# A change to a kernel

A Trainium2 kernel in raw Bass. Each change is traced through the code before it is run; then its result is given, and at the end why.

## The inputs

From the reference program:

~~~python
D_MODEL = 1024
BATCH = 1
SEQ = 512
DEPTH = 1
CHUNK = 64
N_MIXERS = 3
N_LAYERS_A = len(range(0, DEPTH, N_MIXERS))
N_LAYERS_B = len(range(1, DEPTH, N_MIXERS))
N_LAYERS_C = len(range(2, DEPTH, N_MIXERS))
RMS_EPS = 1e-6
D_FF = 4 * D_MODEL
CONV_W = 4
GDN_DK = 128
GDN_DV = 128
GDN_HEADS = D_MODEL // GDN_DK
GDN_QK = GDN_HEADS * GDN_DK
GDN_V = GDN_HEADS * GDN_DV
GDN_CONV_CH = 2 * GDN_QK + GDN_V
GDN_IN = GDN_CONV_CH + GDN_V + 2 * GDN_HEADS
S5_GROUP = 16
S5_GROUPS = D_MODEL // S5_GROUP
S5_STATE = 64
M2_INNER = 2 * D_MODEL
M2_HEAD_DIM = 64
M2_HEADS = M2_INNER // M2_HEAD_DIM
M2_GROUPS = 8
M2_HPG = M2_HEADS // M2_GROUPS
M2_STATE = 128
M2_BC = M2_GROUPS * M2_STATE
M2_CONV_CH = M2_INNER + 2 * M2_BC
M2_IN = M2_INNER + M2_CONV_CH + M2_HEADS
HEAD_DIM = 64
CONV_HEADS = 4
ATTN_HEADS = 8
SGU_HEADS = 4
CONV_W_2 = CONV_HEADS * HEAD_DIM
ATTN_W = ATTN_HEADS * HEAD_DIM
SGU_W = SGU_HEADS * HEAD_DIM
D_MIX = CONV_W_2 + ATTN_W + SGU_W
CONV_WIDTH = 3
def setup_inputs(seed=0):
    out = dict(first_inputs(seed))
    for name, value in second_inputs(seed + 1).items():
        if name != "x":
            out[name + "_2"] = value
    return out
def setup_inputs(seed=0):
    import zlib
    import numpy as np
    out = dict(_drawn_inputs(seed))
    spreads = {}
    factors = {'norm_mlp_g': 2.73,
     'gdn_o_norm_g': 3.709,
     'q_norm_g_2': 5.472,
     'k_norm_g_2': 7.43,
     'sgu_norm_g_2': 6.456,
     'sgu_b_2': 4.743,
     'norm3_g_2': 35.703}
    for name, (base, spread) in spreads.items():
        noise = np.random.default_rng([zlib.crc32(name.encode()), seed]).standard_normal(out[name].shape)
        drawn = base * np.exp(spread * noise) if base else spread * noise
        out[name] = __import__('jax').numpy.asarray(drawn.astype(out[name].dtype))
    for name, factor in factors.items():
        out[name] = (out[name] * factor).astype(out[name].dtype)
    return out
~~~

## The kernel

This version passes the check below. Parts that the changes do not touch are left out, as marked.

~~~python
from contextlib import ExitStack
import numpy as np
import concourse.bass as bass
from concourse import mybir
ACT = mybir.ActivationFunctionType
ALU = mybir.AluOpType
F32 = mybir.dt.float32
F32R = mybir.dt.float32r
BF16 = mybir.dt.bfloat16
P = 128
T = 512
D = 1024
KT = D // P
H = 8
C = T // P
EPS = 1e-6
LEVELS = 7
FF_GROUPS = 4
PAIRS = 4
TAPS = 4
HD = 64
TAPS2 = 3
LN_EXP = "natural_log_exp_and_others"
NEG = -1e30
U_OUT1 = 4 * H
U_FF1 = U_OUT1 + KT
U_PLE = U_FF1 + 16 * FF_GROUPS
U_ATT = U_PLE + 2
U_CONV = U_ATT + 4 * PAIRS
U_OUT2 = U_CONV + 6
U_FF2 = U_OUT2 + KT
U_GATE = U_FF2 + 16 * FF_GROUPS
U_END = U_GATE + KT
PC = {}
# ... lines 35 to 40 left out
NPAR = _n
ZAT = ((0, 0, 0), (1, 0, T), (2, 0, 2 * T), (1, 3 * P, T + 3 * P))
ZBANK = ((0, T), (T, T), (2 * T, 2 * P))
ZW = 2 * T + 2 * P
CST = 1280
class Unit:
    def __init__(self, const, reg=0, per=0):
        if isinstance(reg, int):
            const, reg, per = const + reg * per, 0, 0
        assert per % 4 == 0
        self.const, self.reg, self.per = const, reg, per
    def plus(self, n):
        return Unit(self.const + n, self.reg, self.per)
    def number(self, n=0):
        return self.const + n if self.per == 0 else self.reg * self.per + (self.const + n)
    def half(self, n=0):
        return self.const // 2 + n if self.per == 0 else self.reg * (self.per // 2) + (self.const // 2 + n)
    def known_below(self, n):
        return self.per == 0 and self.const < n
def build(nc, a, out):
    ctx = ExitStack()
    with ctx:
        def sb(name, shape, dt=F32):
            return ctx.enter_context(nc.sbuf_tensor(name, shape, dt))
        def bank(name):
            return ctx.enter_context(nc.psum_tensor(name, [P, T], F32))
        def sem(name):
            return ctx.enter_context(nc.semaphore(name))
# ... lines 69 to 80 left out
        def W(n, m=1):
            return work[:, n * T:(n + m) * T]
        def ch(ap, c):
            return ap[:, c * P:(c + 1) * P]
        def c3(ap):
            return ap.rearrange("p (c t) -> p c t", c=C)
        def ch5(ap, n):
            return ap[:, n * T:(n + 1) * T]
        def over_chunks(m):
            return m.unsqueeze(1).broadcast_to([P, C, P])
        def pc(name, n=0):
            lo = {"fn_g": NPAR, "q_g8": NPAR + KT}.get(name) or PC[name][0]
            return par[:, lo + n:lo + n + 1]
# ... lines 94 to 98 left out
        S = W(28)[:, 0:P]
# ... lines 100 to 107 left out
        proj = nc.dram_tensor("proj", (P, KT, T), F32, kind="Internal").ap()
        rows = nc.dram_tensor("rows", (2, C, H, P), F32, kind="Internal").ap()
        s_par, s_x, s_cst, s_wab = sem("params_in"), [sem(f"x_in{n}") for n in range(4)], sem("const_in"), sem("wab_in")
        w_in = [sem(f"weights_in{n}") for n in range(2)]
        hi_done, lo_done, unit_done = sem("hi_done"), sem("lo_done"), sem("unit_done")
        evac = [sem(f"acc_evacuated{n}") for n in range(2)]
        sqs, accs_t, rs_mm, lnd, rst = sem("squares"), sem("sq_sums"), sem("rstd_mm"), sem("ln_done"), sem("rstd_ready")
        hn_done, xh_done, xl_done = sem("hn_done"), sem("xh_done"), sem("xl_done")
        g_act, g_dve, g_pe, g_dma = sem("gate_act"), sem("gate_dve"), sem("gate_pe"), sem("gate_rows_out")
        rows_in, cur_done, conv_st = sem("rows_in"), sem("cur_done"), sem("conv_steps")
        silu_d, ksq_d, kss_mm, kln, krs, kqn = (sem("silu_done"), sem("kq_squared"), sem("kq_sums"), sem("kq_ln"),
# ... lines 119 to 170 left out
        def exists(u):
            return u.per != 0 or u.const < U_END
        def load_unit(sp, n, b):
            if not isinstance(n, int) or n >= 2:
                sp.wait_ge(lo_done, n - 1)
            sp.dma_start(raw[b][:].unsqueeze(1), a["weights"][:, bass.ds(n, 1), :]).then_inc(w_in[b], 16)
        def load_units(sp, first, last):
            with sp.Fori(first // 2, last // 2) as n:
                for b in range(2):
                    load_unit(sp, n * 2 + b, b)
        def split_hi(act, u):
            act.wait_ge(w_in[u.const % 2], u.half(1) * 16)
            if not u.known_below(4):
                act.wait_ge(unit_done, u.number(-3))
            nc.scalar.activation(wh[u.const % 4][:], raw[u.const % 2][:], ACT.Copy).then_inc(hi_done, 1)
        def split_lo(dve, u):
            dve.wait_ge(hi_done, u.number(1))
            if not u.known_below(4):
                dve.wait_ge(unit_done, u.number(-3))
            nc.vector.tensor_tensor(wl[u.const % 4][:], raw[u.const % 2][:], wh[u.const % 4][:].bitcast(F32),
                                    ALU.subtract).then_inc(lo_done, 1)
# ... lines 192 to 208 left out
        def run_unit(pe, u, mh, ml, gate=None, order=range(KT), freed=None):
            for _ in unit_steps(pe, u, mh, ml, gate, order, freed):
                pass
# ... lines 212 to 240 left out
        def pe_gate_steps(pe):
            def mm():
                pe.wait_ge(g_dve, 1)
                for k in range(KT):
                    hi, lo = wh[3][:, k * 16:(k + 1) * 16], wl[3][:, k * 16:(k + 1) * 16]
                    nc.tensor.matmul(ps[1][0:16, :], hi, yh[:, k, :], start=(k == 0), stop=False)
                    nc.tensor.matmul(ps[1][0:16, :], hi, yl[:, k, :], start=False, stop=False)
                    last = nc.tensor.matmul(ps[1][0:16, :], lo, yh[:, k, :], start=False, stop=(k == KT - 1))
                last.then_inc(g_pe, 1)
            def tr():
                pe.wait_ge(g_dve, 2)
                for c in range(C):
                    last = nc.tensor.transpose(ps[2][:, c * 16:(c + 1) * 16], ch(W(22), c)[0:16, :], ident[0:16, 0:16])
                last.then_inc(g_pe, 1)
            def cum():
                pe.wait_ge(g_dve, 5)
                nc.tensor.matmul(ps[3][:, 0:32], tri, small[:, 96:128], start=True, stop=True)
                nc.tensor.matmul(ps[3][:, 32:64], ones, small[:, 96:128], start=True, stop=True).then_inc(g_pe, 1)
            def row():
                pe.wait_ge(g_dve, 8)
                nc.tensor.transpose(ps[4][0:64, 0:P], tabs[:, 0:64], ident).then_inc(g_pe, 1)
            return [mm, tr, cum, row]
        def pe_head_steps(pe, i):
# ... lines 264 to 280 left out
            def level1():
                pe.wait_ge(m0_d, i)
                if not isinstance(i, int) or i > 1:
                    pe.wait_ge(oln, b)
                for c in range(C):
                    last = nc.tensor.transpose(ch(ps[4], c), ch(Mb[0], c), ident)
                last.then_inc(l1_d, 1)
            def x(n):
                def step():
                    pe.wait_ge(m_d, b * 6 + n)
                    pe.wait_ge(t_d, b * 6 + n)
                    for c in range(C):
                        last = nc.tensor.matmul(ch(ps[0], c), ch(Mb[n % 2], c), ch(Ti, c), start=True, stop=True)
                    last.then_inc(x_d, 1)
                return step
# ... lines 296 to 310 left out
            def w():
                pe.wait_ge(tt_d, i * LEVELS)
                for c in range(C):
                    last = nc.tensor.matmul(ch(ps[1], c), ch(kb, c), ch(TT, c), start=True, stop=True)
                last.then_inc(w_d, 1)
# ... lines 316 to 332 left out
            def os(c):
                def step():
                    pe.wait_ge(vn_d, b * 4 + c + 1)
                    if c < C - 1:
                        nc.tensor.matmul(ps[4][:, 0:P], ch(kd, c), ch(vn, c), start=True, stop=True).then_inc(su_d, 1)
                    if c == 0 and (not isinstance(i, int) or i > 1):
                        pe.wait_ge(o1_d, b)
                    last = nc.tensor.matmul(ch(ps[5], c), ch(vn, c), ch(qkd, c), start=(c == 0), stop=True)
                    if c == C - 1:
                        last.then_inc(o_d, 1)
                return step
            def norm():
                pe.wait_ge(osq_d, i)
                nc.tensor.matmul(ps[4][:], ones, osq, start=True, stop=True).then_inc(oss_d, 1)
            return ([first, level1] + [s for n in range(1, 7) for s in (x(n), tx(n))]
                    + [w] + [s for c in range(C) for s in (v(c), os(c))] + [norm])
        def pe_kq_norm(pe, i, n):
            if n == 0 and (not isinstance(i, int) or i > 0):
                pe.wait_ge(nw_d, i)
                pe.wait_ge(tt_d, i * LEVELS)
            pe.wait_ge(ksq_d, i * 2 + n + 1)
            nc.tensor.matmul(ps[1 + n][:], ones, (sk, sq)[n], start=True, stop=True).then_inc(kss_mm, 1)
        FILL = [4, 2, 2, 1, 2, 1, 2, 1, 2, 1, 2, 1, 2, 1, 0, 1, 1, 0, 1, 0, 1, 0, 2, 2]
        KQ_AT = {18: 0, 19: 1}
        assert sum(FILL) == 4 * KT
        LAST_FILL = [3, 2, 1, 0, 1, 0, 1, 0, 1, 0, 1, 0, 1, 1, 0, 0, 0, 0, 0, 0, 0, 0, 1, 1]
        assert sum(LAST_FILL) == 2 * (KT - 1)
        def pe_out_steps(pe):
# ... lines 361 to 374 left out
            yield
        def pe_gdn(pe, i, head, project, out_steps=None):
            def units():
                for n in range(4):
                    if not head:
                        yield from unit_steps(pe, Unit(n), yh, yl, x_gate if n == 0 else None)
                    else:
                        if n == 0 and isinstance(i, int):
                            pe.wait_ge(xl_done, KT)
                        yield from unit_steps(pe, Unit(n, i, 4), xh, xl)
            todo = units()
            def x_gate(k):
                pe.wait_ge(x_lo, k + 1)
            if head:
                for at, step in enumerate(pe_head_steps(pe, i)):
                    step()
# ... lines 391 to 421 left out
                    def gate(k):
                        pe.wait_ge(xl_done, x0 + k + 1)
# ... lines 424 to 431 left out
                    def gate(k):
                        pe.wait_ge(yl_done, hid_count(base, g) + k + 1)
                run_unit(pe, u, yh, yl, gate, freed=freed if n == KT - 1 else None)
        def hid_count(base, g):
            return (0 if base == U_FF1 else FF_GROUPS * KT) + g * KT
        def rstd_mm(pe, sums):
            pe.wait_ge(accs_t, sums)
            nc.tensor.matmul(ps[0][:], ones, accb, start=True, stop=True).then_inc(rs_mm, 1)
# ... lines 440 to 445 left out
            def vtok():
                u = Unit(U_ATT - 4 + 2, i, 4)
                pe.wait_ge(evac[u.const % 2], u.half(1))
                pe.wait_ge(qk_ln, i * 2)
                for c in range(C):
                    last = nc.tensor.transpose(ch(ps[4], c), ch(vr, c), ident)
                last.then_inc(vt_mm, 1)
            def scores(n):
                rows_ = slice(HD * n, HD * (n + 1))
                def step():
                    if n == 0:
                        pe.wait_ge(qk_n, i * 2)
                    if n > 0 or past:
                        pe.wait_ge(aw_d, b * 2 + n)
                    for kb, (z, at, _) in enumerate(ZAT):
                        nc.tensor.matmul(ps[z][:, at:at + T - kb * P], ch(kn, kb)[rows_, :], qn[rows_, kb * P:],
                                         start=(kb < 3), stop=False, skip_group_check=True)
                    for kb, (z, at, _) in enumerate(ZAT):
                        last = nc.tensor.matmul(ps[z][:, at:at + P], ident, negm, start=False, stop=False,
                                                skip_group_check=True)
                    last.then_inc(z_d, 1)
                return step
            def suffix(n):
                def step():
                    pe.wait_ge(sp_d, b * 2 + n + 1)
                    for kb, (z, at, _) in enumerate(ZAT):
                        for k2 in range(kb, C):
                            at2, w2 = ZAT[k2][2], T - k2 * P
                            last = nc.tensor.matmul(ps[z][:, at + (k2 - kb) * P:at + T - kb * P],
                                                    ntri if k2 == kb else nones, spz[:, at2:at2 + w2],
                                                    start=False, stop=(k2 == C - 1), skip_group_check=True)
                    last.then_inc(lw_d, 1)
                return step
            def attend(n):
                def step():
                    pe.wait_ge(aw_d, b * 2 + n + 1)
                    if n == 0:
                        pe.wait_ge(vt_d, i)
                        if past:
                            pe.wait_ge(al_d, b)
                    for kb, (_, _, at) in enumerate(ZAT):
                        last = nc.tensor.matmul(ps[3][HD * n:HD * (n + 1), kb * P:], ch(vt, kb)[:, HD * n:HD * (n + 1)],
                                                aw[:, at:at + T - kb * P], start=(kb == 0), stop=(kb == C - 1))
                    last.then_inc(av_d, 1)
                return step
            return [vtok, scores(0), suffix(0), attend(0), scores(1), suffix(1), attend(1)]
        def pe_qk_sum(pe, i, n):
            pe.wait_ge(qk_sq, i * 2 + n + 1)
            if not isinstance(i, int) or i > 0:
                pe.wait_ge(qk_ln, i * 2)
                pe.wait_ge(vt_d, i)
            nc.tensor.matmul(ps[5 - n][:], blk, (qs, ks)[n], start=True, stop=True).then_inc(qk_sum, 1)
# ... lines 498 to 511 left out
        ATT_FILL = [0, 8, 4, 0, 8, 4, 8]
        def pe_att(pe, i, head, project):
            normed = not (isinstance(i, int) and i == PAIRS)
            if not head:
                pe.wait_ge(s_cst, 32)
                def gate(k):
                    pe.wait_ge(xl_done, 2 * KT + k + 1)
# ... lines 519 to 531 left out
            def units():
                for n in range(4):
                    yield from unit_steps(pe, Unit(U_ATT + n, i, 4), xh, xl)
            todo, done = units(), 0
            for at, step in enumerate(pe_pair_steps(pe, i)):
                step()
                for _ in range(ATT_FILL[at]):
                    next(todo)
                    done += 1
                    if normed and done in (16, 24):
                        pe_qk_sum(pe, i, done // 8 - 2)
            for _ in todo:
# ... lines 544 to 569 left out
        def mixed_gate(k):
            if k < 2:
                nc.tensor.wait_ge(y_lo, (1, 4)[k])
            elif k == 2:
                nc.tensor.wait_ge(al_d, PAIRS)
            elif k >= 6:
                nc.tensor.wait_ge(y_lo, k - 4)
        def pe_final(pe):
            for n in range(KT):
                def gate(k):
                    pe.wait_ge(xl_done, 4 * KT + k + 1)
                run_unit(pe, Unit(U_GATE + n), xh, xl, gate if n == 0 else None)
                if n == 0:
                    rstd_mm(pe, 4 * KT)
# ... lines 584 to 618 left out
        def act_rstd(act, n, src, dst, scale, bias=0.0):
            act.wait_ge(rs_mm, n)
            nc.scalar.activation(dst, src, ACT.Ln, scale=scale, bias=EPS).then_inc(lnd, 1)
            act.wait_ge(lnd, n)
            nc.scalar.activation(dst, dst, ACT.Exp, scale=-0.5).then_inc(rst, 1)
        def act_silu(act, i, n, buf):
            nc.scalar.activation(buf, buf, ACT.Silu).then_inc(silu_d, 1)
        def act_gate_steps(act):
            def s1():
                act.wait_ge(g_dve, 4)
                nc.scalar.activation(small[:, 64:96], small[:, 0:32], ACT.Abs).then_inc(g_act, 1)
                act.wait_ge(g_act, 2)
                nc.scalar.activation(small[:, 64:96], small[:, 64:96], ACT.Exp, scale=-1.0).then_inc(g_act, 1)
                act.wait_ge(g_act, 3)
                nc.scalar.activation(small[:, 64:96], small[:, 64:96], ACT.Ln, bias=1.0).then_inc(g_act, 1)
                nc.scalar.activation(small[:, 128:160], small[:, 32:64], ACT.Exp, scale=-1.0).then_inc(g_act, 1)
                nc.scalar.activation(small[:, 160:168], par[:, PC["a_log"][0]:PC["a_log"][1]], ACT.Exp).then_inc(g_act, 1)
            def s2():
                act.wait_ge(g_dve, 8)
                nc.scalar.activation(tabs[:, 64:96], tabs[:, 0:32], ACT.Exp).then_inc(g_act, 1)
                nc.scalar.activation(tabs[:, 96:160], tabs[:, 96:160], ACT.Exp).then_inc(g_act, 1)
            def s3():
                act.wait_ge(g_dve, 10)
                act.dma_start(rows.rearrange("s c h t -> (s c h) t"), W(23)[0:64, 0:P]).then_inc(g_dma, 16)
            return s1, s2, s3
        def act_rows(act, i):
            for s, dst in ((0, grow), (1, brow)):
                src = rows[s][:, bass.ds(i, 1), :].rearrange("c a t -> (c a) t").partition_broadcast(P)
                act.dma_start(c3(dst), src).then_inc(rows_in, 16)
        def act_gdn(act, i, head, project):
            b = i - 1
            nonfirst = not isinstance(i, int) or i > 0
            def xcopy(n):
                act.wait_ge(x_d, b * 6 + n)
                if n > 1 or not isinstance(i, int) or i > 1:
                    act.wait_ge(xt_d, b * 6 + n - 1)
                nc.scalar.activation(Xs, ps[0][:], ACT.Copy).then_inc(xs_d, 1)
            def take(n, split=True):
                u = Unit(n, i, 4)
                if split:
                    split_hi(act, u.plus(2))
                act.wait_ge(unit_done, u.number(1))
                if n < 3:
                    if n > 0 or nonfirst:
                        act.wait_ge(conv_st, i * 12 + 4 * n)
                    else:
                        act.wait_ge(zp, 1)
                    nc.scalar.activation(xpad[:, 3:3 + T], acc[u.const % 2][:], ACT.Copy).then_inc(evac[u.const % 2], 1)
                else:
                    nc.scalar.activation(graw, acc[u.const % 2][:], ACT.Copy).then_inc(evac[u.const % 2], 1)
            def normed(first, last):
                for k in range(first, last):
                    act.wait_ge(xr_d, k + 1)
                    nc.scalar.activation(xh[:, k, :], W(11 + k), ACT.Copy, scale=pc("mix_g", k)).then_inc(xh_done, 1)
            if head:
                act.wait_ge(darg_d, i)
                nc.scalar.activation(dec, dec, ACT.Exp).then_inc(dec_d, 1)
                split_hi(act, Unit(1, i, 4))
                if not isinstance(i, int) or i > 1:
                    act.wait_ge(unit_done, Unit(-1, i, 4).number(1))
                    nc.scalar.activation(graw, acc[1][:], ACT.Copy).then_inc(evac[1], 1)
                if not isinstance(i, int) or i > 1:
                    act.wait_ge(qd_d, b)
                act.wait_ge(rows_in, i * 32)
                nc.scalar.activation(eg, grow, ACT.Exp).then_inc(eg_d, 1)
                xcopy(1)
                if project:
                    take(0)
                xcopy(2)
                xcopy(3)
                if project:
                    take(1)
                xcopy(4)
                xcopy(5)
                if project:
                    split_hi(act, Unit(4, i, 4))
                xcopy(6)
                if project:
                    take(2, split=False)
                    act.wait_ge(lt_d, i)
                    act.wait_ge(eg_d, i)
                    act_rows(act, i)
            else:
                s1, s2, s3 = act_gate_steps(act)
                split_hi(act, Unit(2))
                normed(0, 3)
                s1()
                split_hi(act, Unit(3))
                s2()
                split_hi(act, Unit(4))
                normed(3, KT)
                s3()
            if project:
                if head:
                    act_nw(act, i)
                    act_gs(act, i)
                act.wait_ge(conv_st, i * 12 + 4)
                nc.scalar.activation(kc, kc, ACT.Silu).then_inc(silu_d, 1)
                act.wait_ge(conv_st, i * 12 + 8)
                nc.scalar.activation(qc, qc, ACT.Silu).then_inc(silu_d, 1)
                act.wait_ge(silu_d, i * 4 + 2)
                nc.scalar.activation(sk, kc, ACT.Square).then_inc(ksq_d, 1)
                nc.scalar.activation(sq, qc, ACT.Square).then_inc(ksq_d, 1)
                act.wait_ge(conv_st, i * 12 + 12)
                nc.scalar.activation(vc, vc, ACT.Silu).then_inc(silu_d, 1)
            else:
                act_nw(act, i)
                act_gs(act, i)
            act.preload_act_table_set(LN_EXP)
            if project:
                for n, buf in enumerate((sk, sq)):
                    act.wait_ge(kss_mm, i * 2 + n + 1)
                    nc.scalar.activation(buf, ps[1 + n][:], ACT.Ln, bias=EPS).then_inc(kln, 1)
                for n, buf in enumerate((sk, sq)):
                    act.wait_ge(kln, i * 2 + n + 1)
                    nc.scalar.activation(buf, buf, ACT.Exp, scale=-0.5).then_inc(krs, 1)
                if not head:
                    act.wait_ge(g_dma, 16)
                    act_rows(act, i)
            if head:
                act.wait_ge(o_d, i)
                nc.scalar.activation(osq, ps[5][:], ACT.Square).then_inc(osq_d, 1)
                act.wait_ge(oss_d, i)
                nc.scalar.activation(osq, ps[4][:], ACT.Ln, scale=1.0 / P, bias=EPS).then_inc(oln, 1)
                act.wait_ge(oln, i)
                nc.scalar.activation(osq, osq, ACT.Exp, scale=-0.5).then_inc(ors, 1)
        def act_nw(act, i):
            act.wait_ge(w_d, i)
            nc.scalar.activation(nw, ps[1][:], ACT.Copy, scale=-1.0).then_inc(nw_d, 1)
        def act_gs(act, i):
            if not isinstance(i, int) or i > 1:
                act.wait_ge(yb_d, i - 1)
            act.wait_ge(evac[1], i * 2)
            nc.scalar.activation(gs, graw, ACT.Silu).then_inc(silu_d, 1)
        act_nrm = [KT]
        def act_norm_tile(act, m, b, half, gname):
            n = act_nrm[0]
            act_nrm[0] += 1
            act.wait_ge(evac[b], half)
            nc.scalar.activation(xh[:, m, :], h[:, m, :], ACT.Copy, scale=pc(gname, m)).then_inc(xh_done, 1)
            if n > KT:
                act.wait_ge(accs_t, n - KT)
            nc.scalar.activation(W(26), h[:, m, :], ACT.Square).then_inc(sqs, 1)
            if gname == "fn_g":
                if m > 0:
                    act.wait_ge(sums2, m)
                nc.scalar.activation(sq2, h[:, m, :], ACT.Square, scale=pc("fin_g", m)).then_inc(sqs2, 1)
        def act_mlp(act, base, g, first, last, gname):
            for n in range(KT):
                u = Unit(base + n, g, 16)
                split_hi(act, u.plus(2))
                if first and n == 0:
                    act_rstd(act, 2 if base == U_FF1 else 3, ps[0][:], rstd, 1.0 / D)
                cnt = hid_count(base, g) + n
                act.wait_ge(evac[u.const % 2], u.half(1))
                if not isinstance(cnt, int) or cnt > 0:
                    act.wait_ge(yl_done, cnt)
                nc.scalar.activation(hs, hr, ACT.Square).then_inc(hid_sq, 1)
                act.wait_ge(hid_sq, cnt + 1)
                nc.scalar.activation(yh[:, n, :], hs, ACT.Copy).then_inc(hid_h, 1)
            for n in range(KT):
                u = Unit(base + KT + n, g, 16)
                if exists(u.plus(2)):
                    split_hi(act, u.plus(2))
                if last and base == U_FF1 and n == KT - 1:
                    act.wait_ge(p_in, 16)
                    act.wait_ge(y_free, 1)
                    nc.scalar.activation(ph, praw, ACT.Copy).then_inc(p_hi, 1)
                if last:
                    act_norm_tile(act, n, u.const % 2, u.half(1), gname)
        hr, hs = W(24), W(25)
        def act_rsqrt(act, buf, src, scale, summed, summed_n, ln_sem, rs_sem, n):
            act.wait_ge(summed, summed_n)
            nc.scalar.activation(buf, src, ACT.Ln, scale=scale, bias=EPS).then_inc(ln_sem, 1)
            act.wait_ge(ln_sem, n)
            nc.scalar.activation(buf, buf, ACT.Exp, scale=-0.5).then_inc(rs_sem, 1)
        def act_proj(act, n):
            u = U_PLE + n
            split_hi(act, Unit(u + 2))
            if n == 1:
                act.wait_ge(p_lo, 1)
# ... lines 800 to 807 left out
            act.dma_start(proj[:, 4 * n:4 * n + 4, :], stage[n].rearrange("p (k t) -> p k t", t=T)).then_inc(pp_out[n], 16)
        def act_att(act, i, head, project):
            b = i - 1
            past = not isinstance(i, int) or i > 1
            normed = not (isinstance(i, int) and i == PAIRS)
            def hi(n):
                split_hi(act, Unit(U_ATT + n + 2, i, 4))
            def soft(n):
                act.wait_ge(z_d, b * 2 + n + 1)
                if n > 0 or past:
                    act.wait_ge(sp_d, b * 2 + n)
                for z, (at, w) in enumerate(ZBANK):
                    last = nc.scalar.activation(az[:, at:at + w], ps[z][:, 0:w], ACT.Abs)
                last.then_inc(abs_d, 1)
                act.wait_ge(abs_d, b * 2 + n + 1)
                nc.scalar.activation(az, az, ACT.Exp, scale=-1.0).then_inc(ez_d, 1)
                act.wait_ge(ez_d, b * 2 + n + 1)
                nc.scalar.activation(az, az, ACT.Ln, bias=1.0).then_inc(lz_d, 1)
            def weights(n):
                act.wait_ge(lw_d, b * 2 + n + 1)
                if n > 0 or past:
                    act.wait_ge(av_d, b * 2 + n)
                for z, (at, w) in enumerate(ZBANK):
                    last = nc.scalar.activation(aw[:, at:at + w], ps[z][:, 0:w], ACT.Exp)
                last.then_inc(aw_d, 1)
            def square(n):
                u = Unit(U_ATT + n, i, 4)
                act.wait_ge(evac[u.const % 2], u.half(1))
                if head:
                    act.wait_ge(qk_n, i * 2)
                nc.scalar.activation((qs, ks)[n], (qr, kr)[n], ACT.Square).then_inc(qk_sq, 1)
            def rsqrt(n):
                act_rsqrt(act, (qs, ks)[n], ps[5 - n][:], 1.0 / HD, qk_sum, i * 2 + n + 1, qk_ln, qk_rs, i * 2 + n + 1)
            if not head:
                act_proj(act, 0)
                act_rsqrt(act, rf, ps[0][:], 1.0 / D, rs2_mm, 1, ln2, rs2, 1)
# ... lines 844 to 862 left out
            weights(0)
            if normed:
                square(0)
            soft(1)
            if normed:
                square(1)
                rsqrt(0)
            hi(2)
            weights(1)
            if normed:
                rsqrt(1)
            hi(3)
        def act_conv_sgu(act):
# ... lines 876 to 879 left out
            for t in range(2):
                act.wait_ge(gelu_d, 3 + t)
                nc.scalar.activation((qs, ks)[t], ch5(uv, 2 + t), ACT.Square).then_inc(sg_sq, 1)
            split_hi(act, Unit(U_CONV + 6))
            act.preload_act_table_set(LN_EXP)
            for t in range(2):
# ... lines 886 to 889 left out
            nc.scalar.activation(vtok[0], ps[0][:], ACT.Copy).then_inc(sg_cp[0], 1)
            split_hi(act, Unit(U_CONV + 7))
            for t in range(2):
                act.wait_ge(sg_y, t + 1)
# ... lines 894 to 896 left out
        def act_final(act):
            act_rstd(act, 4, ps[0][:], rstd, 1.0 / D)
            for n in range(KT):
                u = Unit(U_GATE + n)
                if exists(u.plus(2)):
                    split_hi(act, u.plus(2))
                act.wait_ge(evac[u.const % 2], u.half(1))
                nc.scalar.activation(gz[n % 2], gz[n % 2], ACT.Sigmoid).then_inc(gate_s, 1)
        @block.scalar
        def _(act):
            act.preload_act_table_set(LN_EXP)
            act.wait_ge(s_par, 16)
            for k in range(KT):
# ... lines 910 to 912 left out
                if k == 1:
                    split_hi(act, Unit(0))
                nc.scalar.activation(W(11 + k), h[:, k, :], ACT.Square).then_inc(sqs, 1)
            act.wait_ge(s_wab, 16)
            nc.scalar.activation(wh[3][:, 0:P], W(21)[:, 0:P], ACT.Copy).then_inc(g_act, 1)
            split_hi(act, Unit(1))
            act_rstd(act, 1, ps[0][:], W(20), 1.0 / D)
            act_gdn(act, 0, False, True)
# ... lines 921 to 924 left out
            for n in range(KT):
                u = Unit(U_OUT1 + n)
                split_hi(act, u.plus(2))
                act_norm_tile(act, n, u.const % 2, u.half(1), "mlp_g")
            act_mlp(act, U_FF1, 0, True, False, None)
# ... lines 930 to 938 left out
            for n in range(KT):
                u = Unit(U_OUT2 + n)
                split_hi(act, u.plus(2))
                act_norm_tile(act, n, u.const % 2, u.half(1), "n2_g")
            act_mlp(act, U_FF2, 0, True, False, None)
# ... lines 944 to 953 left out
            def masks(i):
                b = i - 1
                pool.wait_ge(lt_d, i)
                for n in range(1, LEVELS):
                    if n == 1 and (not isinstance(i, int) or i > 1):
                        pool.wait_ge(x_d, b * 6)
                    if n == 2:
                        pool.wait_ge(tt_d, b * LEVELS + 1)
                        pool.wait_ge(l1_d, i)
                    if n > 2:
                        pool.wait_ge(x_d, b * 6 + n - 2)
                    nc.gpsimd.tensor_tensor(c3(Mb[n % 2]), c3(Lt), over_chunks(ch(cst, n)), ALU.mult).then_inc(m_d, 1)
# ... lines 966 to 968 left out
        def dve_gate_steps(dve):
            ab = small[:, 0:64].rearrange("p (x c h) -> p c x h", x=2, c=C)
            def s1():
                dve.wait_ge(g_pe, 1)
                nc.vector.tensor_tensor(W(22)[0:16, :], ps[1][0:16, :], W(20)[0:16, :], ALU.mult).then_inc(g_dve, 1)
            def s2():
                dve.wait_ge(g_pe, 2)
                src = ps[2][:, 0:64].rearrange("p (c x h) -> p x c h", x=2, c=C)
                dtb = par[:, PC["dt_b"][0]:PC["dt_b"][1]].unsqueeze(1).broadcast_to([P, C, H])
                nc.vector.tensor_tensor(small[:, 0:32].rearrange("p (c h) -> p c h", c=C), src[:, 0], dtb,
                                        ALU.add).then_inc(g_dve, 1)
                nc.vector.tensor_copy(small[:, 32:64].rearrange("p (c h) -> p c h", c=C), src[:, 1]).then_inc(g_dve, 1)
                dve.wait_ge(g_act, 6)
                nc.vector.scalar_tensor_tensor(out=small[:, 64:96], in0=small[:, 0:32], scalar=0.0, in1=small[:, 64:96],
                                               op0=ALU.max, op1=ALU.add).then_inc(g_sp, 1)
                dve.wait_ge(g_sp, 1)
                ea = small[:, 160:168].unsqueeze(1).broadcast_to([P, C, H])
                nc.vector.scalar_tensor_tensor(out=small[:, 96:128].rearrange("p (c h) -> p c h", c=C),
                                               in0=small[:, 64:96].rearrange("p (c h) -> p c h", c=C), scalar=-1.0, in1=ea,
                                               op0=ALU.mult, op1=ALU.mult).then_inc(g_dve, 1)
                nc.vector.tensor_scalar(small[:, 128:160], small[:, 128:160], 1.0, None, ALU.add).then_inc(g_sp, 1)
                dve.wait_ge(g_sp, 2)
                nc.vector.reciprocal(tabs[:, 32:64], small[:, 128:160]).then_inc(g_dve, 1)
                dve.wait_ge(g_pe, 3)
                nc.vector.tensor_copy(tabs[:, 0:32], ps[3][:, 0:32]).then_inc(g_dve, 1)
                nc.vector.tensor_copy(tabs[:, 128:160], ps[3][:, 32:64]).then_inc(g_sp, 1)
                dve.wait_ge(g_sp, 3)
                dve.wait_ge(g_dve, 7)
                nc.vector.tensor_tensor(tabs[:, 96:128], tabs[:, 128:160], tabs[:, 0:32], ALU.subtract).then_inc(g_dve, 1)
            def s3():
                dve.wait_ge(g_act, 8)
                nc.vector.tensor_tensor(tabs[:, 64:96], tabs[:, 64:96], tabs[:, 32:64], ALU.mult).then_inc(g_dve, 1)
                dve.wait_ge(g_pe, 4)
                dve.wait_ge(g_dve, 9)
                nc.vector.tensor_copy(W(23)[0:64, 0:P], ps[4][0:64, 0:P]).then_inc(g_dve, 1)
            return s1, s2, s3
        g_sp = sem("gate_dve_inner")
        def tc(table, c):
            return tcur[:, table * C + c:table * C + c + 1]
        def dve_gdn(dve, i, head, project):
            b = i - 1
            def cur():
                if head:
                    nc.vector.tensor_copy(tcur.unsqueeze(2), tab5[:, :, bass.ds(b, 1)]).then_inc(cur_done, 1)
                if project:
                    nc.vector.tensor_copy(cwc.unsqueeze(2), cwall[:, :, bass.ds(i, 1)]).then_inc(cur_done, 1)
# ... lines 1015 to 1021 left out
                def tap(j):
                    return cwc[:, sec * TAPS + j:sec * TAPS + j + 1]
# ... lines 1024 to 1030 left out
            def conv(n):
                for _ in conv_steps(n):
                    pass
            def upd(n):
                dve.wait_ge(xt_d, b * 6 + n) if n == 6 else dve.wait_ge(tx_d, b * 5 + n)
                if n < 6:
                    nc.vector.tensor_tensor(Ti, ps[1][:], Ti, ALU.add).then_inc(t_d, 1)
                    dve.wait_ge(xt_d, b * 6 + n)
                nc.vector.tensor_tensor(TT, ps[2][:], TT, ALU.add).then_inc(tt_d, 1)
            def take(n):
                split_lo(dve, Unit(n + 2))
                dve.wait_ge(unit_done, n + 1)
                if n > 0:
                    dve.wait_ge(conv_st, 4 * n)
                nc.vector.tensor_tensor(xpad[:, 3:3 + T], acc[n % 2][:], W(20), ALU.mult).then_inc(evac[n % 2], 1)
                conv(n)
            def normed(first, last):
                for k in range(first, last):
                    dve.wait_ge(xh_done, k + 1)
                    nc.vector.scalar_tensor_tensor(out=xl[:, k, :], in0=W(11 + k), scalar=pc("mix_g", k),
                                                   in1=xh[:, k, :].bitcast(F32), op0=ALU.mult, op1=ALU.subtract).then_inc(xl_done, 1)
            cur()
            if head:
                dve.wait_ge(cur_done, i * 2)
                dve.wait_ge(rows_in, i * 32)
                for c in range(C):
                    ins = nc.vector.tensor_scalar(ch(dec, c), ch(grow, c), tc(0, c), 0.0, ALU.subtract, ALU.min)
                ins.then_inc(darg_d, 1)
                dve.wait_ge(dec_d, i)
                nc.vector.tensor_tensor(c3(dec), c3(dec), over_chunks(tri), ALU.mult).then_inc(dm_d, 1)
                dve.wait_ge(dm_d, i)
                nc.vector.tensor_tensor(Lt, dec, brow, ALU.mult).then_inc(lt1_d, 1)
                dve.wait_ge(lt1_d, i)
                dve.wait_ge(kk_d, i)
                nc.vector.tensor_tensor(Lt, ps[0][:], Lt, ALU.mult).then_inc(lt_d, 1)
                dve.wait_ge(lt_d, i)
                nc.vector.tensor_tensor(c3(Mb[0]), c3(Lt), over_chunks(ch(cst, 0)), ALU.mult).then_inc(m0_d, 1)
                dve.wait_ge(qk_d, i)
                nc.vector.tensor_tensor(qkd, ps[1][:], dec, ALU.mult).then_inc(qkd_d, 1)
                dve.wait_ge(m0_d, i)
                nc.vector.tensor_tensor(c3(TT), c3(Mb[0]), over_chunks(ident), ALU.add).then_inc(tt_d, 1)
                split_lo(dve, Unit(1, i, 4))
                dve.wait_ge(l1_d, i)
                nc.vector.tensor_tensor(c3(Ti), c3(ps[4][:]), over_chunks(ident), ALU.add).then_inc(t_d, 1)
                dve.wait_ge(ktr_d, i)
                for c in range(C):
                    nc.vector.tensor_scalar(ch(kb, c), ch(ps[2], c), tc(2, c), None, ALU.mult)
                    ins = nc.vector.tensor_scalar(ch(kd, c), ch(ps[2], c), tc(3, c), None, ALU.mult)
                ins.then_inc(ktok_d, 1)
                if project:
                    split_lo(dve, Unit(2, i, 4))
                upd(1)
                dve.wait_ge(vtr_d, i)
                for c in range(C):
                    ins = nc.vector.tensor_scalar(ch(vb, c), ch(ps[3], c), tc(1, c), None, ALU.mult)
                ins.then_inc(vb_d, 1)
                upd(2)
                if project:
                    conv(0)
                upd(3)
                if not isinstance(i, int) or i > 1:
                    dve_output(dve, b)
                upd(4)
                if project:
                    split_lo(dve, Unit(3, i, 4))
                dve.wait_ge(eg_d, i)
                nc.vector.tensor_tensor(qd, qT, eg, ALU.mult).then_inc(qd_d, 1)
                upd(5)
                if project:
                    conv(1)
                upd(6)
                v_taps = conv_steps(2)
                for c in range(C):
                    dve.wait_ge(v_d, b * 4 + c + 1)
                    nc.vector.tensor_copy(ch(vn, c), ch(ps[3], c)).then_inc(vn_d, 1)
                    if c < C - 1:
                        dve.wait_ge(su_d, b * 3 + c + 1)
                        if c == 0:
                            nc.vector.tensor_copy(S, ps[4][:, 0:P]).then_inc(s_d, 1)
                        else:
                            dve.wait_ge(s_d, b * 3 + c)
                            nc.vector.scalar_tensor_tensor(out=S, in0=S, scalar=tc(4, c), in1=ps[4][:, 0:P],
                                                           op0=ALU.mult, op1=ALU.add).then_inc(s_d, 1)
                    if project and c < 2:
                        next(v_taps)
                        next(v_taps)
                if project:
                    split_lo(dve, Unit(4, i, 4))
            else:
                s1, s2, s3 = dve_gate_steps(dve)
                take(0)
                s1()
                s2()
                normed(0, 3)
                take(1)
                s3()
                normed(3, 5)
                take(2)
                normed(5, KT)
                dve.wait_ge(unit_done, 4)
                nc.vector.tensor_tensor(graw, acc[1][:], W(20), ALU.mult).then_inc(evac[1], 1)
            if project:
                for n, (dst, src, rs) in enumerate(((kT, kc, sk), (qT, qc, sq))):
                    dve.wait_ge(krs, i * 2 + n + 1)
                    sc = (1.0, float(P) ** -0.5)[n]
                    nc.vector.scalar_tensor_tensor(out=dst, in0=src, scalar=sc, in1=rs, op0=ALU.mult, op1=ALU.mult)\
                      .then_inc(kqn, 1)
        def dve_output(dve, i):
            b = i - 1
            if True:
                dve.wait_ge(ors, i)
                nc.vector.tensor_tensor(yb, ps[5][:], osq, ALU.mult).then_inc(o1_d, 1)
                dve.wait_ge(o1_d, i)
                dve.wait_ge(silu_d, i * 4)
                nc.vector.scalar_tensor_tensor(out=yb, in0=yb, scalar=pc("onorm_g"), in1=gs, op0=ALU.mult,
                                               op1=ALU.mult).then_inc(yb_d, 1)
                dve.wait_ge(yb_d, i)
                nc.vector.tensor_scalar(yh[:, bass.ds(b, 1), :], yb.unsqueeze(1), 1.0, None, ALU.mult).then_inc(yh_d, 1)
                dve.wait_ge(yh_d, i)
                nc.vector.tensor_tensor(yl[:, bass.ds(b, 1), :], yb.unsqueeze(1),
                                        yh[:, bass.ds(b, 1), :].bitcast(F32), ALU.subtract).then_inc(yl_d, 1)
        tile_n = [KT]
        def dve_stream_tile(dve, m, u, gname):
            b = u.const % 2
            dve.wait_ge(unit_done, u.number(1))
            nc.vector.tensor_tensor(h[:, m, :], acc[b][:], h[:, m, :], ALU.add).then_inc(evac[b], 1)
            if gname is None:
                return
            n = tile_n[0]
            tile_n[0] += 1
            dve.wait_ge(xh_done, n + 1)
            nc.vector.scalar_tensor_tensor(out=xl[:, m, :], in0=h[:, m, :], scalar=pc(gname, m),
                                           in1=xh[:, m, :].bitcast(F32), op0=ALU.mult, op1=ALU.subtract).then_inc(xl_done, 1)
            dve.wait_ge(sqs, n + 1)
            if m == 0:
                ins = nc.vector.tensor_copy(accb, W(26))
            else:
                dve.wait_ge(accs_t, n - KT)
                ins = nc.vector.tensor_tensor(accb, accb, W(26), ALU.add)
            ins.then_inc(accs_t, 1)
            if gname == "fn_g":
                dve.wait_ge(sqs2, m + 1)
                if m == 0:
                    ins = nc.vector.tensor_copy(sum2, sq2)
                else:
                    dve.wait_ge(sums2, m)
                    ins = nc.vector.tensor_tensor(sum2, sum2, sq2, ALU.add)
                ins.then_inc(sums2, 1)
        def dve_mlp(dve, base, g, first, last, gname):
            for n in range(KT):
                u = Unit(base + n, g, 16)
                b = u.const % 2
                split_lo(dve, u.plus(2))
                cnt = hid_count(base, g) + n
                dve.wait_ge(unit_done, u.number(1))
                if first and n == 0:
                    dve.wait_ge(rst, 2 if base == U_FF1 else 3)
                if not isinstance(cnt, int) or cnt > 0:
                    dve.wait_ge(hid_sq, cnt)
                nc.vector.scalar_tensor_tensor(out=hr, in0=acc[b][:], scalar=0.0, in1=rstd, op0=ALU.max,
                                               op1=ALU.mult).then_inc(evac[b], 1)
                dve.wait_ge(hid_h, cnt + 1)
                nc.vector.tensor_tensor(yl[:, n, :], hs, yh[:, n, :].bitcast(F32), ALU.subtract).then_inc(yl_done, 1)
            for n in range(KT):
                u = Unit(base + KT + n, g, 16)
                if exists(u.plus(2)):
                    split_lo(dve, u.plus(2))
                if last and base == U_FF1 and n == KT - 1:
                    dve.wait_ge(p_hi, 1)
                    nc.vector.tensor_tensor(pl, praw, ph.bitcast(F32), ALU.subtract).then_inc(p_lo, 1)
                dve_stream_tile(dve, n, u, gname if last else None)
        def dve_take(dve, i, n, dst):
            u = Unit(U_ATT + n, i, 4)
            dve.wait_ge(unit_done, u.number(1))
            nc.vector.tensor_tensor(dst, acc[u.const % 2][:], tscale, ALU.mult).then_inc(evac[u.const % 2], 1)
        def dve_att(dve, i, head, project):
            b = i - 1
            past = not isinstance(i, int) or i > 1
            normed = not (isinstance(i, int) and i == PAIRS)
            def lo(n):
                split_lo(dve, Unit(U_ATT + n + 2, i, 4))
            def softplus(n):
                dve.wait_ge(lz_d, b * 2 + n + 1)
                if n > 0 or past:
                    dve.wait_ge(lw_d, b * 2 + n)
                for z, (at, w) in enumerate(ZBANK):
                    last = nc.vector.scalar_tensor_tensor(out=spz[:, at:at + w], in0=ps[z][:, 0:w], scalar=0.0,
                                                          in1=az[:, at:at + w], op0=ALU.max, op1=ALU.add)
                last.then_inc(sp_d, 1)
            def normal(n):
                dve.wait_ge(qk_rs, i * 2 + n + 1)
                if head:
                    dve.wait_ge(z_d, i * 2)
                nc.vector.scalar_tensor_tensor(out=(qn, kn)[n], in0=(qr, kr)[n], scalar=pc(("q_g8", "k_g")[n]),
                                               in1=(qs, ks)[n], op0=ALU.mult, op1=ALU.mult).then_inc(qk_n, 1)
            def gating():
                u = Unit(U_ATT + 3, i, 4)
                dve.wait_ge(unit_done, u.number(1))
                if isinstance(i, int):
                    nc.vector.tensor_tensor(ch5(uv, i), acc[u.const % 2][:], tscale, ALU.mult).then_inc(evac[u.const % 2], 1)
                else:
                    dst = uv.rearrange("p (j t) -> p j t", t=T)[:, bass.ds(i, 1), :]
                    nc.vector.tensor_tensor(dst, acc[u.const % 2][:].unsqueeze(1), tscale.unsqueeze(1), ALU.mult)\
                      .then_inc(evac[u.const % 2], 1)
            if not head:
                split_lo(dve, Unit(U_PLE + 2))
                split_lo(dve, Unit(U_PLE + 3))
# ... lines 1238 to 1261 left out
            softplus(0)
            dve_take(dve, i, 0, qr if normed else conv_in[0])
            lo(1)
            dve_take(dve, i, 1, kr if normed else conv_in[1])
            softplus(1)
            lo(2)
            if normed:
                normal(0)
                dve.wait_ge(vt_mm, i)
            dve_take(dve, i, 2, vr if normed else conv_in[2])
            if not normed:
                dve_conv(dve, 0)
            lo(3)
            if normed:
                normal(1)
                gating()
# ... lines 1278 to 1301 left out
            def y_low(n, k, src):
                dve.wait_ge(y_hi, n + 1)
                nc.vector.tensor_tensor(yl[:, k, :], src, yh[:, k, :].bitcast(F32), ALU.subtract).then_inc(y_lo, 1)
            def gate(t):
                dve.wait_ge(sg_mm, t + 1)
                bias = bsT[:, t * P:(t + 1) * P].unsqueeze(1).broadcast_to([P, C, P])
                nc.vector.tensor_tensor(c3(sgy[t]), c3(ps[2 + t][:]), bias, ALU.add).then_inc(sg_b, 1)
                dve.wait_ge(sg_b, t + 1)
                nc.vector.tensor_tensor(sgy[t], sgy[t], ch5(uv, t), ALU.mult).then_inc(sg_y, 1)
# ... lines 1311 to 1330 left out
            def finish(n):
                dve.wait_ge(gate_s, n + 1)
                nc.vector.tensor_tensor(gz[n % 2], gz[n % 2], ch5(pp, n), ALU.mult).then_inc(gate_p, 1)
                dve.wait_ge(gate_p, n + 1)
                nc.vector.tensor_tensor(h[:, n, :], h[:, n, :], gz[n % 2], ALU.add).then_inc(h_final, 1)
# ... lines 1336 to 1394 left out
def constants():
    j, i = np.mgrid[0:P, 0:P]
    keep = np.concatenate([j == i, j >= 0, j <= i], axis=1).astype(np.float32)
    levels = []
    for n in range(LEVELS):
        s = 1 << n
        levels.append((j // (2 * s) == i // (2 * s)) & (j // s % 2 == 0) & (i // s % 2 == 1))
    levels = np.where(np.concatenate(levels, axis=1), np.float32(-1), np.float32(0))
    second = np.concatenate([np.where(j >= i, -1.0, 0.0), np.full((P, P), -1.0), np.where(i <= j, NEG, 0.0),
                             np.where(j // HD == i // HD, 1.0, 0.0)], axis=1).astype(np.float32)
    return keep, levels, second
def pack(weights):
    def unit(w, col, row=0):
        return w[row:row + D, col:col + P].reshape(KT, P, P).transpose(1, 0, 2).reshape(P, D)
# ... lines 1409 to 1425 left out
def kernel(**x):
    import concourse.bacc as bacc
    from concourse.bass_utils import run_bass_kernel_spmd
    return launch(x, bacc, run_bass_kernel_spmd)
def launch(x, bacc, run):
    def tiles(v):
        return np.asarray(v).reshape(-1, P).T
# ... lines 1433 to 1435 left out
    params = np.concatenate([
        tiles(x["norm_mix_g"][0]), tiles(x["norm_mlp_g"][0]), tiles(x["final_norm_g"]), tiles(x["norm1_g_2"][0]),
        tiles(x["norm2_g_2"][0]), tiles(x["norm3_g_2"][0]), cw, cw2, tiles(x["gdn_o_norm_g"][0]),
        tiles(np.tile(x["q_norm_g_2"][0], 2)), tiles(np.tile(x["k_norm_g_2"][0], 2)), tiles(x["sgu_norm_g_2"][0]),
# ... lines 1440 to 1453 left out
    a = {k: nc.dram_tensor("in_" + k, v.shape, mybir.dt.from_np(v.dtype), kind="ExternalInput").ap() for k, v in arrays.items()}
    out = nc.dram_tensor("outT", (D, T), F32, kind="ExternalOutput").ap()
# ... lines 1456 to 1459 left out
~~~

## The check

Each version is built for the chip and then run in the instruction-level simulator with its race detector on. The run must end, and the outputs must be finite and agree with the reference within bounds. A version can fail by a data race, a semaphore race, a deadlock, NaN or inf, wrong values, a read of memory that it has not written, or a refusal by the build. The simulator fills memory that was never written with NaN and refuses most reads of bytes that still belong to an earlier tile. The race detector takes semaphore waits and drains, with what follows from them, as order. Queue order serves between TensorE's matmuls and transposes, except in the row-tile case below; on another engine it does not order a compute instruction's write after an earlier compute instruction's read, whatever the distance. It also counts as data races, when nothing orders them, two engines on one PSUM bank and 32-partition quadrant, reads included; two matmuls from different row tiles of one tiling mode into one bank and quadrant; and two Pool instructions in which different Q7 cores both read or both write the same 16 partitions, the cores being counted from each operand's start partition. A wait on an engine's compute instruction covers its earlier compute instructions. Most reads of SBUF or PSUM bytes last written under another tensor's name are refused, padding included.

## Change 1, to the kernel above

~~~diff
--- before.py
+++ after.py
@@ -701,13 +701,13 @@
             else:
                 s1, s2, s3 = act_gate_steps(act)
                 split_hi(act, Unit(2))
+                act.wait_ge(g_pe, 1)
+                split_hi(act, Unit(3))
                 normed(0, 3)
                 s1()
-                split_hi(act, Unit(3))
+                split_hi(act, Unit(4))
                 s2()
-                split_hi(act, Unit(4))
                 normed(3, KT)
-                s3()
             if project:
                 if head:
                     act_nw(act, i)
@@ -719,6 +719,8 @@
                 act.wait_ge(silu_d, i * 4 + 2)
                 nc.scalar.activation(sk, kc, ACT.Square).then_inc(ksq_d, 1)
                 nc.scalar.activation(sq, qc, ACT.Square).then_inc(ksq_d, 1)
+                if not head:
+                    s3()
                 act.wait_ge(conv_st, i * 12 + 12)
                 nc.scalar.activation(vc, vc, ACT.Silu).then_inc(silu_d, 1)
             else:
@@ -1120,13 +1122,12 @@
                 s1, s2, s3 = dve_gate_steps(dve)
                 take(0)
                 s1()
+                take(1)
                 s2()
                 normed(0, 3)
-                take(1)
+                take(2)
                 s3()
-                normed(3, 5)
-                take(2)
-                normed(5, KT)
+                normed(3, KT)
                 dve.wait_ge(unit_done, 4)
                 nc.vector.tensor_tensor(graw, acc[1][:], W(20), ALU.mult).then_inc(evac[1], 1)
             if project:
~~~

### Trace

1. The hunks.
- ACT, `act_gdn`, branch without `head`: after `split_hi(act, Unit(2))` it adds `act.wait_ge(g_pe, 1)` and issues Unit(3) before `normed(0, 3)`. Unit(4) moves between `s1()` and `s2()`, and `s3()` leaves the branch. Touches wh[3], wh[0], raw[1], raw[0], hi_done.
- ACT, `project` part: `s3()` (wait g_dve 10, DMA of W(23) to `rows`, g_dma) comes after the two Squares.
- DVE, `dve_gdn`: the order becomes take(0), s1, take(1), s2, normed(0,3), take(2), s3, normed(3,KT). Touches xpad, acc, wl, evac, conv_st, g_dve, g_sp.

2. Does the early Unit(3) overwrite gate weights? `mm` reads wh[3] and wl[3], and its last matmul increments g_pe to 1. ACT waits for that value before writing wh[3]. Unit(3) itself needs `w_in[1]` at (1+1)*16 = 32, and `known_below(4)` skips the unit_done wait. For wl[3], `split_lo(Unit(3))` waits hi_done >= 4, which follows the ACT write and so `mm`. Both halves are ordered.

3. Can the new g_pe wait form a circle? `mm` waits g_dve 1, while the printed `s1` raises g_dve to 2 only after g_pe 1, so the first count comes from left-out code before it. DVE take(0) needs hi_done 3 (Unit(2), issued before the wait) and unit_done 1. The printed lines give no edge from `mm` back to hi_done 4. The raw[1] load for unit 3 needs lo_done >= 2, from units 0 and 1.

4. Counts through the gate, by hand.
- DVE s1: g_pe 1, then g_dve 2.
- take(1): hi_done 4, unit_done 2, conv_st 4, xpad, evac[1] to 1, conv(1).
- s2: g_pe 2, then g_dve 3 and 4. ACT s1 waits 4 and takes g_act from 1 to 6 (Abs 2, Exp 3, Ln 4, Exp 5, Exp 6). DVE's g_act 6 passes and g_dve reaches 5, then 6; `cum` gives g_pe 3; g_dve reaches 7 and 8.
- ACT: Unit(4) needs `w_in[0]` 48 and unit_done `number(-3)` = 1; its load needs lo_done 3, from take(0). hi_done becomes 5. Then s2 gives g_act 8.
- take(2): hi_done 5 comes after ACT s1, whose g_dve 4 precedes take(2). It then needs unit_done 3 and conv_st 8.
- s3: g_act 8, g_dve 9, g_pe 4, g_dve 10. `row` waits only g_dve 8, already reached before take(2).

5. Does `normed` cross? ACT normed(0,3) comes before ACT s1; DVE normed(0,3) waits xh_done 3 after s2. ACT normed(3,KT) has no wait on DVE s3, and DVE normed(3,KT) runs last. No cycle here.

6. PE order is the sensitive point. DVE now needs unit_done 2 before s2, hence before g_dve 5 and `cum`. If `cum` stood before the end of unit 1 on PE, everything would stop. `tr` needs only g_dve 2, which precedes take(1). The placement of the gate steps among the units is in left-out `pe_gdn` lines, so a hang cannot be established from print.

7. Is ACT s3 too late or too early? ACT first needs conv_st 4 and 8, from take(0) and take(1). Then g_dve 10 comes from DVE s3, which needs g_act 8, issued earlier on ACT. The later `act.wait_ge(g_dma, 16)` still precedes `act_rows`, and Silu(vc) needs conv_st 12, also earlier than DVE s3.

8. PSUM: `pe_kq_norm` writes ps[1] and ps[2] after ksq_d 1 and 2. DVE's ps[1] read ended before g_dve 2. Its ps[2] reads ended by g_dve 4, which ACT s1 awaited before the Squares. Thus moving the Squares ahead of s3 exposes neither bank. DVE reads ps[4] in s3 before g_dve 10, and ACT awaits that before the rows DMA that feeds head 1.

9. Could new conv writes hit W(22) or W(23)? conv(1) now runs before DVE's wait on g_pe 2, the increment of `tr`, which reads W(22). The buffers of qc and conv scratch are defined in left-out lines; no printed alias shows an overlap. W(23) is written only after conv(2), and its DMA ends before `rows` is read. xpad reuse is held by `dve.wait_ge(conv_st, 4 * n)`.

10. Weighing: every printed wait has a producer that does not depend on it, and values are unchanged because only order moved. The riskiest access is the early write of wh[3], closed by `act.wait_ge(g_pe, 1)`, with wl[3] closed through hi_done. What remains is a possible hang from the unseen PE placement, and less so the unseen W(22) map. The forecast is a pass.

Verdict before the run: it passes the check (chance of passing: 78 in 100).

### Result

The version passed the check.

## Why change 1 passed

A near version failed with a data race:

~~~text
RaceCondition: Single-core race (core 0)
WRITE(wh3) without proper synchronization with prior op READ(wh3) which is PE instruction #34, but this WRITE is only synchronized with PE instructions through #32.
Prior Instruction I-243 :  PE Matmult out=[dt.float32@ps1_set:[[512, 16], [1, 512]]] in=[dt.float32r@yl_set:[[4096, 128], [1, 512]], dt.float32r@wh3_set:[[1024, 128], [1, 16]]] start_tensor_calc=False stop_tensor_calc=False tile_size=(128, 32) tile_position=(0, 0) 
[cut]
~~~

From that version to this one:

~~~diff
--- before.py
+++ after.py
@@ -702,4 +702,5 @@
                 s1, s2, s3 = act_gate_steps(act)
                 split_hi(act, Unit(2))
+                act.wait_ge(g_pe, 1)
                 split_hi(act, Unit(3))
                 normed(0, 3)
~~~

The easiest place to break is wh[3]. Before it holds Unit(3), its first 128 columns hold the gate weights: `nc.scalar.activation(wh[3][:, 0:P], W(21)[:, 0:P], ACT.Copy)`. The PE step `mm` reads them in 16 of its 24 matmuls, the two per `k` that take `hi`; the other eight read wl[3]. `split_hi(act, Unit(3))` overwrites wh[3], and its own waits do not cover `mm`: it waits only on w_in[1] at 32, because `known_below(4)` skips the unit_done wait.

In the earlier passing kernel the write stood after `s1()`, whose `act.wait_ge(g_dve, 4)` follows DVE's `dve.wait_ge(g_pe, 1)`. The change moves the write ahead of `s1()`, so that order is lost. `act.wait_ge(g_pe, 1)` restores it: the last matmul of `mm` carries the increment, and a wait on an engine's compute instruction covers its earlier compute instructions.

The near version differs by this line alone. Its message names the pair: a write of wh3 against the read by I-243, PE #34, with the write ordered only through #32. I-243 moves yl against wh3, which matches `mm`'s second kind of matmul. The deciding rule, that a write needs a semaphore order after an earlier read on another engine, comes from the check's terms and the message. wl[3] is safe in turn, since `split_lo` waits hi_done 4.

On a chip. No chip run of this version is shown, and a pass in the simulator leaves that open.

The trace in hindsight. Step 2 decided it: the new wait on g_pe orders both wh[3] and, through hi_done 4, wl[3]. Steps 3, 6 and 9 rested partly on left-out lines: the first g_dve count, the place of the gate steps among PE's units, and the buffers behind qc and the conv scratch. The pass settles in the simulator that PE's order does not hang with take(1) ahead of s2, and that no reported conflict on W(22) or W(23) arises.

To carry over. When a write to a buffer with a second, temporary use is moved ahead of a step, list the waits inside that step: one of them may have been the only order after the temporary reader, and another order after that reader's last instruction, such as a direct wait on it, must replace it.
